# A change to a kernel

A Trainium2 kernel in Tile for eight cores. Each change is traced through the code before it is run; then its result is given, and at the end why.

## The reference

~~~python
import jax, jax.numpy as jnp
from jax import lax
import numpy as np
D_MODEL = 2048
BATCH = 1
SEQ = 256
DEPTH = 2
CHUNK = 64
N_MIXERS = 2
POOL_WINDOWS = (2, 4, 8, 16)
N_POOL_GROUPS = len(POOL_WINDOWS)
POOL_GROUP_DIM = D_MODEL // N_POOL_GROUPS
HGRN_EXPAND = 128
HGRN_HEADS = D_MODEL // HGRN_EXPAND
HGRN_DK = HGRN_EXPAND
HGRN_DV = D_MODEL // HGRN_HEADS
D_FF = -(-8 * D_MODEL // (3 * 256)) * 256
N_MOD = 6
EPS = 1e-6
kernel_name = 'hybrid_pool_hgrn2_adaln_trunk'
def rms_norm(x, gain):
    xf = x.astype(jnp.float32)
    y = xf * lax.rsqrt(jnp.mean(xf * xf, axis=-1, keepdims=True) + EPS)
    return (y * gain.astype(jnp.float32)).astype(x.dtype)
def pool_mixer(h, w_group, chan_scale):
    B, S, D = h.shape
    hg = h.astype(jnp.float32).reshape(B, S, N_POOL_GROUPS, POOL_GROUP_DIM)
    cs = jnp.cumsum(hg, axis=1)
    pos = jnp.arange(1, S + 1, dtype=jnp.float32)
    outs = []
    for g, w in enumerate(POOL_WINDOWS):
        csg = cs[:, :, g]
        lo = jnp.concatenate([jnp.zeros((B, w, POOL_GROUP_DIM), jnp.float32), csg[:, :S - w]], axis=1)
        mean = (csg - lo) / jnp.minimum(pos, float(w))[None, :, None]
        outs.append(mean - hg[:, :, g])
    d = jnp.stack(outs, axis=2).astype(h.dtype)
    y = jnp.einsum('bsgc,gcd->bsgd', d, w_group).reshape(B, S, D)
    return y * chan_scale
def hgrn_lower_bounds(lb_params):
    p = jax.nn.softmax(lb_params.astype(jnp.float32), axis=0)
    return jnp.cumsum(p, axis=0) - p[0]
def hgrn2_mixer(h, w_in, w_out, out_norm_gain, lower_bound):
    B, S, D = h.shape
    nc = S // CHUNK
    proj = h @ w_in
    q, f_pre, v, g_out = jnp.split(proj, 4, axis=-1)
    f = lower_bound + (1.0 - lower_bound) * jax.nn.sigmoid(f_pre.astype(jnp.float32))
    log_f = jnp.log(f)
    k = 1.0 - f
    def to_chunks(t, dh):
        return t.astype(jnp.float32).reshape(B, nc, CHUNK, HGRN_HEADS, dh).transpose(1, 0, 3, 2, 4)
    qc = to_chunks(q, HGRN_DK)
    kc = to_chunks(k, HGRN_DK)
    vc = to_chunks(v, HGRN_DV)
    bc = jnp.cumsum(to_chunks(log_f, HGRN_DK), axis=3)
    mask = jnp.tril(jnp.ones((CHUNK, CHUNK), dtype=bool))
    def step(state, xs):
        q_c, k_c, v_c, b_c = xs
        diff = b_c[:, :, :, None, :] - b_c[:, :, None, :, :]
        decay = jnp.exp(jnp.where(mask[:, :, None], diff, -jnp.inf))
        scores = jnp.einsum('bhtd,bhsd,bhtsd->bhts', q_c, k_c, decay)
        o = (jnp.einsum('bhts,bhsv->bhtv', scores, v_c)
             + jnp.einsum('bhtd,bhdv->bhtv', q_c * jnp.exp(b_c), state))
        b_end = b_c[:, :, -1, :]
        state = (state * jnp.exp(b_end)[..., None]
                 + jnp.einsum('bhsd,bhsv->bhdv', k_c * jnp.exp(b_end[:, :, None, :] - b_c), v_c))
        return state, o
    state0 = jnp.zeros((B, HGRN_HEADS, HGRN_DK, HGRN_DV), jnp.float32)
    _, o = lax.scan(step, state0, (qc, kc, vc, bc))
    o = o.transpose(1, 0, 3, 2, 4).reshape(B, S, HGRN_HEADS, HGRN_DV)
    o = o * lax.rsqrt(jnp.mean(o * o, axis=-1, keepdims=True) + EPS)
    o = o.reshape(B, S, D) * out_norm_gain.astype(jnp.float32) * jax.nn.silu(g_out.astype(jnp.float32))
    return o.astype(h.dtype) @ w_out
def swiglu(h, w_in, w_out):
    a, b = jnp.split(h @ w_in, 2, axis=-1)
    return (jax.nn.silu(a) * b) @ w_out
def setup_float32(seed: int = 0) -> dict:
    key = jax.random.key(0)
    ks = jax.random.split(key, 16)
    n_pool = (DEPTH + 1) // 2
    n_hgrn = DEPTH // 2
    D, G = D_MODEL, POOL_GROUP_DIM
    nrm = jax.random.normal
    f32 = jnp.float32
    return {
        'x': nrm(ks[0], (BATCH, SEQ, D), f32),
        'c': nrm(ks[1], (BATCH, D), f32),
        'norm_mix_gain': 1.0 + 0.02 * nrm(ks[2], (DEPTH, D), f32),
        'norm_ffn_gain': 1.0 + 0.02 * nrm(ks[3], (DEPTH, D), f32),
        'w_ada': 0.5 * D ** -0.5 * nrm(ks[4], (DEPTH, D, N_MOD * D), f32),
        'b_ada': 0.02 * nrm(ks[5], (DEPTH, N_MOD * D), f32),
        'pool_w': G ** -0.5 * nrm(ks[6], (n_pool, N_POOL_GROUPS, G, G), f32),
        'pool_scale': 1.0 + 0.02 * nrm(ks[7], (n_pool, D), f32),
        'hgrn_w_in': D ** -0.5 * nrm(ks[8], (n_hgrn, D, 4 * D), f32),
        'hgrn_w_out': D ** -0.5 * nrm(ks[9], (n_hgrn, D, D), f32),
        'hgrn_norm_gain': 1.0 + 0.02 * nrm(ks[10], (n_hgrn, D), f32),
        'hgrn_lb': 1.0 + 0.1 * nrm(ks[11], (DEPTH, D), f32),
        'w_ffn_in': D ** -0.5 * nrm(ks[12], (DEPTH, D, 2 * D_FF), f32),
        'w_ffn_out': D_FF ** -0.5 * nrm(ks[13], (DEPTH, D_FF, D), f32),
        'final_gain': 1.0 + 0.02 * nrm(ks[14], (D,), f32),
    }
def reference_float32(x, c, norm_mix_gain, norm_ffn_gain, w_ada, b_ada, pool_w, pool_scale,
              hgrn_w_in, hgrn_w_out, hgrn_norm_gain, hgrn_lb, w_ffn_in, w_ffn_out, final_gain):
    lower_bounds = hgrn_lower_bounds(hgrn_lb)
    cond = jax.nn.silu(c)
    for layer in range(DEPTH):
        mod = cond @ w_ada[layer] + b_ada[layer]
        sh_m, sc_m, g_m, sh_f, sc_f, g_f = jnp.split(mod[:, None, :], N_MOD, axis=-1)
        h = rms_norm(x, norm_mix_gain[layer]) * (1.0 + sc_m) + sh_m
        j = layer // N_MIXERS
        if layer % N_MIXERS == 0:
            y = pool_mixer(h, pool_w[j], pool_scale[j])
        else:
            y = hgrn2_mixer(h, hgrn_w_in[j], hgrn_w_out[j], hgrn_norm_gain[j],
                            lower_bounds[layer].astype(jnp.float32))
        x = x + g_m * y
        h = rms_norm(x, norm_ffn_gain[layer]) * (1.0 + sc_f) + sh_f
        x = x + g_f * swiglu(h, w_ffn_in[layer], w_ffn_out[layer])
    return rms_norm(x, final_gain)
_drawn_inputs = setup_float32
def setup_float32(seed=0):
    import zlib
    import numpy as np
    out = dict(_drawn_inputs(seed))
    spreads = {}
    factors = {'norm_mix_gain': 5.737,
     'norm_ffn_gain': 6.68,
     'pool_scale': 8.0,
     'hgrn_norm_gain': 8.0,
     'hgrn_lb': 3.54,
     'final_gain': 2.781}
    for name, (base, spread) in spreads.items():
        noise = np.random.default_rng([zlib.crc32(name.encode()), seed]).standard_normal(out[name].shape)
        drawn = base * np.exp(spread * noise) if base else spread * noise
        out[name] = __import__('jax').numpy.asarray(drawn.astype(out[name].dtype))
    for name, factor in factors.items():
        out[name] = (out[name] * factor).astype(out[name].dtype)
    return out
def setup_inputs():
    return {k: jnp.asarray(v).astype(jnp.bfloat16) for k, v in setup_float32(0).items()}
def reference(**inputs):
    out = reference_float32(**{k: v.astype(jnp.float32) for k, v in inputs.items()})
    return jax.tree.map(lambda v: v.astype(jnp.bfloat16), out)
~~~

## The kernel

This version passes the check below.

~~~python
import numpy as np
import ml_dtypes
from concourse import mybir, bass
F32 = mybir.dt.float32
BF = mybir.dt.bfloat16
ALU = mybir.AluOpType
ACT = mybir.ActivationFunctionType
AX = mybir.AxisListType
EPS = 1e-6
NL = 8
LEVELS = (64, 32, 16, 8, 4, 2, 1)
def input_shard_spec():
    return {"w_ffn_out": (None, ("core_a", "core_b", "hbm"), None)}
def _bf(a):
    return np.ascontiguousarray(a).astype(ml_dtypes.bfloat16)
def _pool_table():
    pm = np.zeros((4, 256, 256), np.float32)
    for g, w in enumerate((2, 4, 8, 16)):
        for t in range(256):
            n = min(t + 1, w)
            pm[g, t - n + 1 : t + 1, t] = 1.0 / n
            pm[g, t, t] -= 1.0
    return pm.reshape(4, 2, 128, 256).transpose(0, 2, 1, 3)
def _decay_tables():
    m = np.zeros((128, 9, 128), np.float32)
    mask = np.zeros((128, 9, 128), np.float32)
    for l, h in enumerate(LEVELS):
        for t in range(128):
            b0 = (t // (2 * h)) * 2 * h
            mid = b0 + h
            if t >= mid:
                m[mid : t + 1, 1 + l, t] = 1.0
                mask[b0:mid, 1 + l, t] = 1.0
            else:
                m[t + 1 : mid, 1 + l, t] = 1.0
    for t in range(128):
        m[t + 1 :, 0, t] = 1.0
        m[: t + 1, 8, t] = 1.0
        mask[t, 0, t] = mask[t, 8, t] = 1.0
    return m.reshape(128, 9 * 128), mask.reshape(128, 9 * 128)
def kernel(tc, ins, outs):
    import contextlib
    with contextlib.ExitStack() as ctx:
        _kernel(tc, ins, outs, ctx)
def _kernel(tc, ins, outs, ctx):
    nc = tc.nc
    V, S, T = nc.vector, nc.scalar, nc.tensor
    out = outs[0]
    ET = mybir.EngineType
    def bc(ap, n):
        return ap.unsqueeze(1).to_broadcast([ap.shape[0], n, ap.shape[1]])
    m_np, mask_np = _decay_tables()
    c_id = nc.inline_tensor(_bf(np.eye(128)), name="c_id")
    c_idf = nc.inline_tensor(np.eye(128, dtype=np.float32), name="c_idf")
    c_m = nc.inline_tensor(_bf(m_np), name="c_m")
    c_mask = nc.inline_tensor(_bf(mask_np), name="c_mask")
    c_pool = nc.inline_tensor(_bf(_pool_table()), name="c_pool")
    p_s = nc.sync.partition_id()
    p_a = nc.scalar.partition_id()
    grp_s, grp_a = p_s // 2, p_a // 2
    P = ctx.enter_context(tc.sbuf_pool(name="P", bufs=1))
    W = ctx.enter_context(tc.sbuf_pool(name="W", bufs=1))
    AD = ctx.enter_context(tc.sbuf_pool(name="AD", bufs=6))
    T2 = ctx.enter_context(tc.sbuf_pool(name="T2", bufs=2))
    T1 = ctx.enter_context(tc.sbuf_pool(name="T1", bufs=1))
    PS = ctx.enter_context(tc.psum_pool(name="PS", bufs=6))
    PX = ctx.enter_context(tc.psum_pool(name="PX", bufs=2))
    def pt(shape, dt, name):
        return P.tile(shape, dt, name=name)
    def acc(shape, name):
        return PS.tile(shape, F32, name=name, tag="acc")
    def aux(shape, name):
        return PX.tile(shape, F32, name=name, tag="aux")
    rst0 = pt([128, 8, 2], F32, "rst0")
    rsc = pt([128, 8, 2], F32, "rsc")
    rx = [[pt([128, 8, 2, 129 - h], BF, f"rx{e}{h}") for h in range(2)] for e in range(2)]
    rx.append(rx[0])
    rs = [[pt([128, 8, 1], F32, f"rs{e}{h}") for h in range(2)] for e in range(3)]
    ra = [[pt([128, 8, 2, 128], BF, f"ra{h}") for h in range(2)]] * 2
    rf = [pt([128, 8, 258], BF, f"rf{h}") for h in range(2)]
    rab = [ra[1][1][:].rearrange("p r a f -> p (r a f)")[:, 1024 * i : 1024 * i + 1024].rearrange("p (r a f) -> p r a f", r=8, a=1) for i in range(2)]
    flat = [rst0, rsc] + rx[0] + rx[1] + [t for e in rs for t in e] + ra[0] + rf
    cc = ctx.enter_context(tc.collective(replica_groups=[list(range(8))], shared_outs=[t[:] for t in flat], sems=23))
    next_sem = iter(cc.sems)
    ctx.enter_context(tc.manual_schedule(engines={ET.PE, ET.SP, ET.Activation, ET.DVE, ET.Pool}))
    def gather(dst, src):
        pat = "R p f -> S p R f" if len(dst.shape) == 3 else "R p a f -> S p R a f"
        sem = next(next_sem)
        inc = cc.remote_dma_broadcast_einops(dst[:], src[:], remote_sem=sem, repeat=pat)
        cc.wait_inc(sem, inc, acquire=[dst[:]])
    def alltoall(dst, src):
        sem = next(next_sem)
        inc = cc.remote_dma_broadcast_einops(dst[:], src[:], remote_sem=sem, rearrange="R p S a f -> S p R a f")
        cc.wait_inc(sem, inc, acquire=[dst[:]])
    idb = pt([128, 128], BF, "idb")
    idf = pt([128, 128], F32, "idf")
    onesb = pt([128, 128], BF, "onesb")
    onesf = pt([128, 128], F32, "onesf")
    mm = pt([128, 9 * 128], BF, "mm")
    mask = pt([128, 9, 128], BF, "mask")
    pm = pt([128, 2, 256], BF, "pm")
    rows_c = pt([16, 128], BF, "rows_c")
    rows_p = pt([14, 256], BF, "rows_p")
    rows_q = pt([6, 256], BF, "rows_q")
    xo = pt([128, 2, 256], BF, "xo")
    fgr = pt([128, 256], BF, "fgr")
    scr = AD.tile([128, 16, 256], BF, name="scr", tag="ada")
    xg = scr[:, 0:4, :].rearrange("p a f -> p (a f)").rearrange("p (t f) -> p t f", t=2)
    xn = scr[:, 4:8, :].rearrange("p a f -> p (a f)").rearrange("p (t f) -> p t f", t=2)
    wpool = scr[:, 8:12, :]
    dT = scr[:, 12:16, :]
    V.memset(onesb[:], 1.0)
    V.memset(onesf[:], 1.0)
    x = ins["x"]
    SL = S.dma_start
    own_a = bass.ds(p_a * 256, 256)
    SL(out=rows_c[:], in_=ins["c"][0, :].rearrange("(r f) -> r f", f=128))
    SL(out=idb[:], in_=c_id[:, :])
    SL(out=xo[:], in_=x[0, :, own_a].rearrange("(t p) f -> p t f", p=128))
    warmt = pt([128, 1], F32, "warmt")
    S.activation(warmt[:], onesf[:, 0:1], ACT.Silu)
    SL(out=rows_p[0:12, :], in_=ins["b_ada"][:, :].flatten().rearrange("(m f) -> m f", f=2048)[:, own_a])
    SL(out=rows_p[12:14, :], in_=ins["norm_mix_gain"][:, own_a])
    SL(out=pm[:], in_=c_pool[bass.ds(grp_a, 1), :, :, :].rearrange("o p t f -> p (o t) f"))
    ps = aux([128, 16], "psc")
    T.matmul(ps[:], lhsT=rows_c[:], rhs=idb[0:16, 0:16], start=True, stop=True)
    cond = pt([128, 16], BF, "cond")
    S.activation(cond[:], ps[:], ACT.Silu)
    st0 = pt([128, 2], F32, "st0")
    for t in range(2):
        junk = T1.tile([128, 256], BF, name="junk0", tag="junk0")
        S.activation(junk[:], xo[:, t, :], ACT.Square, accum_out=st0[:, t : t + 1])
    gather(rst0, st0)
    SL(out=rows_q[0:1, :], in_=ins["pool_scale"][:, own_a])
    SL(out=rows_q[1:2, :], in_=ins["hgrn_norm_gain"][:, own_a])
    SL(out=rows_q[2:4, :], in_=ins["norm_ffn_gain"][:, own_a])
    SL(out=rows_q[4:6, :], in_=ins["hgrn_lb"][:, own_a])
    SL(out=idf[:], in_=c_idf[:, :])
    DEPTH = 3
    loads = []
    def L(out, in_):
        i = nc.sync.dma_start(out=out, in_=in_)
        i = getattr(i, "ins", i)
        if len(loads) >= DEPTH:
            tc.add_manual_dep(i, loads[-DEPTH].name,
                              mybir.DependencyInfo(mybir.DependencyClass.Sync, mybir.DependencyReason.DATA), reason="bound the queue")
        loads.append(i)
    def load_sq(src, name):
        t = AD.tile([128, 16, 256], BF, name=name, tag="ada")
        for a, b in ((0, 5), (5, 10), (10, 16)):
            L(t[:, a:b, :], src[128 * a : 128 * b].rearrange("(k p) f -> p k f", p=128))
        return t
    def load_ada(l, n):
        return load_sq(ins["w_ada"][l, :, bass.ds(p_s * 256 + n * 2048, 256)], f"ada{l}{n}")
    def load_wi(l, q):
        t = W.tile([128, 2, 1408], BF, name=f"wi{l}_{q}", tag=f"wi{q}")
        src = ins["w_ffn_in"][l, q * 256 : (q + 1) * 256, :]
        def cols(c0, n):
            return src[:, bass.ds(p_s * 704 + c0, n)].rearrange("(k p) f -> p k f", p=128)
        L(t[:, :, 0:704], cols(0, 704))
        nc.sync.dma_start(out=t[:, :, 704:768], in_=cols(5632 + 640, 64))
        L(t[:, :, 768:1408], cols(5632, 640))
        return t
    wot = []
    def load_wo(l):
        wot.append(W.tile([128, 2048], BF, name=f"wot{l}", tag="wot"))
        wo = []
        for q in range(4):
            t = W.tile([128, 5, 512], BF, name=f"wo{l}_{q}", tag=f"wo{q}")
            src = ins["w_ffn_out"][l, :, q * 512 : (q + 1) * 512]
            L(t[:, 0:3, :], src[0:384, :].rearrange("(k p) f -> p k f", p=128))
            L(t[:, 3:5, :], src[384:640, :].rearrange("(k p) f -> p k f", p=128))
            if q == 0:
                L(wot[l][0:64, :], ins["w_ffn_out"][l, 640:704, :])
            wo.append(t)
        return wo
    def load_h(j):
        return load_sq(ins["hgrn_w_in"][0, :, bass.ds(p_s * 256 + 2048 * j, 256)], f"whin{j}")
    ada = {}
    L(xg, x[0, :, bass.ds(grp_s * 512, 512)].rearrange("(t p) f -> p t f", p=128))
    ada[1] = load_ada(0, 1)
    ada[2] = load_ada(0, 2)
    L(wpool, ins["pool_w"][0, bass.ds(grp_s, 1), :, bass.ds((p_s % 2) * 256, 256)].rearrange("o (k p) f -> p (o k) f", p=128))
    ada[4] = load_ada(0, 4)
    ada[3] = load_ada(0, 3)
    wi0 = [load_wi(0, q) for q in range(8)]
    wo0 = load_wo(0)
    ada[5] = load_ada(0, 5)
    ada[7] = load_ada(1, 1)
    ada[6] = load_ada(1, 0)
    whin = {1: load_h(1), 0: load_h(0)}
    L(mm[:], c_m[:, :])
    whin[2] = load_h(2)
    L(mask[:], c_mask[:, :].rearrange("p (l f) -> p l f", l=9))
    whin[3] = load_h(3)
    ada[8] = load_ada(1, 2)
    ada[10] = load_ada(1, 4)
    whout = load_sq(ins["hgrn_w_out"][0, :, bass.ds(p_s * 256, 256)], "whout")
    ada[9] = load_ada(1, 3)
    wi1 = [load_wi(1, q) for q in range(8)]
    wo1 = load_wo(1)
    ada[11] = load_ada(1, 5)
    L(fgr[:], ins["final_gain"][bass.ds(p_s * 256, 256)].partition_broadcast(128))
    modt = pt([128, 12, 2], F32, "modt")
    par = pt([128, 20, 2], F32, "par")
    def matvec(n):
        ps = aux([128, 2], f"mv{n}")
        for j in range(2):
            for k in range(16):
                T.matmul(ps[:, j : j + 1], lhsT=ada[n][:, k, j * 128 : (j + 1) * 128], rhs=cond[:, k : k + 1],
                         start=(k == 0), stop=(k == 15))
        V.tensor_add(modt[:, n, :], ps[:], par[:, n, :])
    I32 = mybir.dt.int32
    def rstd(o, i, n, w=1, E=V):
        hf = T2.tile([128, 2], F32, name="nh", tag="nh")
        a = T2.tile([128, 2], F32, name="na", tag="na")
        hf, a = hf[:, 0:w], a[:, 0:w]
        E.tensor_scalar(hf, i, 0.5 / n, 0.5 * EPS, op0=ALU.mult, op1=ALU.add)
        E.tensor_scalar(o.bitcast(I32), hf.bitcast(I32), -0.5, 0x5F3759DF - (1 << 22), op0=ALU.mult, op1=ALU.add)
        if E is V:
            for _ in range(2):
                for i in range(w):
                    c = slice(i, i + 1)
                    E.scalar_tensor_tensor(a[:, c], o[:, c], hf[:, c], o[:, c], op0=ALU.mult, op1=ALU.mult)
                for i in range(w):
                    c = slice(i, i + 1)
                    E.scalar_tensor_tensor(o[:, c], a[:, c], 1.5, o[:, c], op0=ALU.subtract, op1=ALU.mult)
            return
        for _ in range(2):
            E.tensor_tensor(a, o, o, op=ALU.mult)
            E.tensor_tensor(a, a, hf, op=ALU.mult)
            E.tensor_scalar(a, a, 1.5, None, op0=ALU.subtract)
            E.tensor_tensor(o, a, o, op=ALU.mult)
    def warm(n):
        ps = aux([128, 128], "warm")
        for i in range(n):
            T.matmul(ps[:], lhsT=onesb[:], rhs=onesb[:], start=True, stop=True)
    ps = aux([128, 2, 14], "psp")
    for s_ in range(2):
        T.matmul(ps[:, s_, :], lhsT=rows_p[:, s_ * 128 : (s_ + 1) * 128], rhs=idb[0:14, 0:14], start=True, stop=True)
    V.tensor_copy(par[:, 0:14, :].rearrange("p r s -> p s r"), ps[:])
    xT = [pt([128, 2, 256], F32, f"xT{i}") for i in range(2)] * 2
    for ct in range(2):
        ps = acc([128, 256], "psxo")
        for t in range(2):
            T.matmul(ps[:, t * 128 : (t + 1) * 128], lhsT=xo[:, t, ct * 128 : (ct + 1) * 128], rhs=idb[:], start=True, stop=True)
        V.tensor_copy(xT[0][:, ct, :], ps[:])
    matvec(1)
    s0o = pt([128, 2], F32, "s0o")
    V.scalar_tensor_tensor(s0o[:], modt[:, 1, :], 1.0, par[:, 12, :], op0=ALU.add, op1=ALU.mult)
    gather(rsc, s0o)
    ss0 = pt([128, 2], F32, "ss0")
    r0 = pt([128, 2], F32, "r0")
    V.tensor_reduce(ss0[:], rst0[:].rearrange("p r t -> p t r"), axis=AX.X, op=ALU.add)
    rstd(r0[:], ss0[:], 2048.0, 2)
    for t in range(2):
        V.tensor_scalar(xn[:, t, :], xg[:, t, :], r0[:, t : t + 1], None, op0=ALU.mult)
    warm(20)
    psd = []
    for ct in range(4):
        ps = acc([128, 256], "psd")
        for t in range(2):
            T.matmul(ps[:], lhsT=xn[:, t, ct * 128 : (ct + 1) * 128], rhs=pm[:, t, :], start=(t == 0), stop=(t == 1))
        psd.append(ps)
    s0 = pt([128, 2, 2], F32, "s0")
    S.copy(s0[:], rsc[:, bass.ds(grp_a * 2, 2), :])
    for ct in range(4):
        V.tensor_scalar(dT[:, ct, :], psd[ct][:], s0[:, ct // 2, ct % 2 : ct % 2 + 1], None, op0=ALU.mult)
    ps = aux([128, 2, 6], "psq")
    for s_ in range(2):
        T.matmul(ps[:, s_, :], lhsT=rows_q[:, s_ * 128 : (s_ + 1) * 128], rhs=idb[0:6, 0:6], start=True, stop=True)
    V.tensor_copy(par[:, 14:20, :].rearrange("p r s -> p s r"), ps[:])
    matvec(2)
    g0 = pt([128, 2], F32, "g0")
    V.tensor_mul(g0[:], modt[:, 2, :], par[:, 14, :])
    for ot in range(2):
        ps = acc([128, 256], "psy")
        for ct in range(4):
            T.matmul(ps[:], lhsT=wpool[:, ct, ot * 128 : (ot + 1) * 128], rhs=dT[:, ct, :], start=(ct == 0), stop=(ct == 3))
        V.scalar_tensor_tensor(xT[1][:, ot, :], ps[:], g0[:, ot : ot + 1], xT[0][:, ot, :], op0=ALU.mult, op1=ALU.add)
    def scale_of(n, gain):
        s_ = pt([128, 2], F32, f"scale{n}")
        V.scalar_tensor_tensor(s_[:], modt[:, n, :], 1.0, par[:, gain, :], op0=ALU.add, op1=ALU.mult)
        return s_
    def send_x(e, xt, s_, shn, h):
        sl = slice(h * 128, h * 128 + 128)
        pay = T1.tile([128, 2, 129 - h], BF, name=f"pay{e}{h}", tag=f"pay{h}")
        for ct in range(2):
            V.tensor_scalar(pay[:, ct, 0:128], xt[:, ct, sl], s_[:, ct : ct + 1], None, op0=ALU.mult)
        if h == 0:
            V.tensor_copy(pay[:, :, 128], modt[:, shn, :])
        gather(rx[e][h], pay)
        sq = T1.tile([128, 2, 128], BF, name="sq", tag=f"sq{h}")
        S.activation(sq[:], xt[:, :, sl], ACT.Square)
        def stats():
            ps = aux([128, 1], "psst")
            for ct in range(2):
                T.matmul(ps[:], lhsT=sq[:, ct, :], rhs=onesb[:, 0:1], start=(ct == 0), stop=(ct == 1))
            stt = T1.tile([128, 1], F32, name=f"stt{e}{h}", tag=f"stt{h}")
            V.tensor_copy(stt[:], ps[:])
            gather(rs[e][h], stt)
        return stats
    def rstat(e, h):
        r = pt([128, 1], F32, f"r{e}{h}")
        sr = pt([128, 1], F32, f"sr{e}{h}")
        E = V if (e, h) in ((0, 0), (0, 1), (1, 0), (2, 1)) else nc.gpsimd
        rv = rs[e][h][:].rearrange("p r o -> p (r o)")
        if E is V:
            V.tensor_reduce(sr[:], rv, axis=AX.X, op=ALU.add)
        else:
            t4 = T2.tile([128, 4], F32, name="t4", tag="t4")
            E.tensor_tensor(t4[:], rv[:, 0:4], rv[:, 4:8], op=ALU.add)
            E.tensor_tensor(t4[:, 0:2], t4[:, 0:2], t4[:, 2:4], op=ALU.add)
            E.tensor_tensor(sr[:], t4[:, 0:1], t4[:, 1:2], op=ALU.add)
        rstd(r[:], sr[:], 2048.0, 1, E)
        dg = T1.tile([128, 128], F32, name="dg", tag=f"dg{h}")
        E.tensor_scalar(dg[:], idf[:], r[:], None, op0=ALU.mult)
        return dg
    def rbcast(dg, h):
        ps = aux([128, 128], "psR")
        T.matmul(ps[:], lhsT=onesf[:], rhs=dg[:], start=True, stop=True)
        R = T1.tile([128, 128], F32, name=f"R{h}", tag=f"R{h}")
        S.copy(R[:], ps[:])
        return R
    class Ffn:
        def __init__(self, l, e, wi, wo):
            self.l, self.e, self.wi, self.wo = l, e, wi, wo
            self.bias = pt([128, 6, 2], F32, f"bias{l}")
            self.u, self.R, self.ps, self.snd = {}, {}, {}, {}
            self.late = None
        def start(self, h):
            if h == 0:
                nc.gpsimd.memset(wot[self.l][64:128, :].bitcast(F32), 0.0)
            self.u[h] = T2.tile([128, 6, 128], BF, name=f"u{self.l}{h}", tag="et")
            V.memset(self.u[h][64:128, 5, :], 0.0)
        def bank(self, h, j):
            n = 129 - h
            self.ps[h, j] = acc([128, 2, n] if j < 5 else [128, n], f"psf{h}")
        def mms(self, h, j, k0, k1, first=True):
            ps = self.ps[h, j]
            for k in range(k0, k1):
                rhs = rx[self.e][h][:, k // 2, k % 2, :]
                w = self.wi[k // 2][:, k % 2, :]
                if j < 5:
                    for ab in range(2):
                        T.matmul(ps[:, ab, :], lhsT=w[:, ab * 768 + j * 128 : ab * 768 + j * 128 + 128], rhs=rhs, start=(k == 0 and ab == 0 and first), stop=(k == 15 and ab == 1), skip_group_check=True)
                else:
                    T.matmul(ps[:], lhsT=w[:, 640:768], rhs=rhs, start=(k == 0), stop=(k == 15))
        def evac(self, h, j):
            ps, R, bias, u = self.ps[h, j], self.R[h], self.bias, self.u[h]
            m = 128 if j < 5 else 64
            t = T2.tile([128, 2, 128], F32, name="tf", tag="tf")
            if j < 5:
                if h == 0:
                    V.tensor_copy(bias[:, j, :], ps[:, :, 128])
                V.tensor_tensor(t[:], ps[:, :, 0:128], bc(R[:], 2), op=ALU.mult)
            else:
                for ab in range(2):
                    lo = 64 * ab
                    if h == 0:
                        V.tensor_copy(bias[0:64, 5, ab : ab + 1], ps[lo : lo + 64, 128:129])
                    V.tensor_tensor(t[0:64, ab, :], ps[lo : lo + 64, 0:128], R[lo : lo + 64, :], op=ALU.mult)
            sg = T2.tile([128, 128], F32, name="sg", tag="sg")
            S.activation(sg[0:m], t[0:m, 0, :], ACT.Silu, bias=bias[0:m, j, 0:1])
            self.flush()
            self.late = lambda: V.scalar_tensor_tensor(u[0:m, j, :], t[0:m, 1, :], bias[0:m, j, 1:2], sg[0:m], op0=ALU.add, op1=ALU.mult)
        def flush(self):
            if self.late:
                self.late()
                self.late = None
        def tile(self, h, j):
            self.bank(h, j)
            self.mms(h, j, 0, 16)
        def out(self, h, q, mid=None, act=None):
            self.flush()
            if q == 0:
                self.snd[h] = T1.tile([128, 8, 2, 128], BF, name=f"snd{self.l}{h}", tag="snd")
            ps = acc([128, 4, 128], f"pso{h}")
            u = self.u[h]
            for o in range(4):
                for k in range(4):
                    T.matmul(ps[:, o, :], lhsT=self.wo[q][:, k, o * 128 : (o + 1) * 128], rhs=u[:, k, :], start=(k == 0 and o == 0), stop=False, skip_group_check=True)
            if mid:
                mid()
            for o in range(4):
                c0 = q * 512 + o * 128
                T.matmul(ps[:, o, :], lhsT=self.wo[q][:, 4, o * 128 : (o + 1) * 128], rhs=u[:, 4, :], start=False, stop=False, skip_group_check=True)
                T.matmul(ps[:, o, :], lhsT=wot[self.l][:, c0 : c0 + 128], rhs=u[:, 5, :], start=False, stop=True, skip_group_check=True)
            dst = self.snd[h][:, 2 * q : 2 * q + 2, :, :].rearrange("p a b f -> p (a b) f")
            if act is None:
                act = q % 2 == 1
            if act:
                S.copy(dst, ps[:])
            else:
                V.tensor_copy(dst, ps[:])
            if q == 3:
                alltoall(ra[self.l][h], self.snd[h])
        def out_ct(self, h, ct, r0, r1, act):
            self.flush()
            if ct == 0 and r0 == 0:
                self.snd[h] = T1.tile([128, 2, 8, 1, 128], BF, name=f"snd{self.l}{h}", tag="snd")
            ps = acc([128, r1 - r0, 128], f"pso{h}")
            u = self.u[h]
            for r in range(r0, r1):
                c0 = (2 * r + ct) * 128
                for k in range(5):
                    T.matmul(ps[:, r - r0, :], lhsT=self.wo[c0 // 512][:, k, c0 % 512 : c0 % 512 + 128], rhs=u[:, k, :], start=(k == 0), stop=False)
                T.matmul(ps[:, r - r0, :], lhsT=wot[self.l][:, c0 : c0 + 128], rhs=u[:, 5, :], start=False, stop=True)
            dst = self.snd[h][:, ct, r0:r1, 0, :]
            if act:
                S.copy(dst, ps[:])
            else:
                V.tensor_copy(dst, ps[:])
            if r1 == 8:
                alltoall(rab[ct], self.snd[h][:, ct])
    def ffn_red(h, xi, xo_, g_):
        ps = aux([128, 2, 128], f"psr{h}")
        for s_ in range(8):
            T.matmul(ps[:], lhsT=idb[:], rhs=ra[0][h][:, s_, :, :], start=(s_ == 0), stop=(s_ == 7))
        sl = slice(h * 128, h * 128 + 128)
        for ct in range(2):
            V.scalar_tensor_tensor(xo_[:, ct, sl], ps[:, ct, :], g_[:, ct : ct + 1], xi[:, ct, sl], op0=ALU.mult, op1=ALU.add)
    matvec(4)
    sf0 = scale_of(4, 16)
    matvec(3)
    stats = [send_x(0, xT[1], sf0, 3, h) for h in range(2)]
    for s_ in stats:
        s_()
    warm(20)
    f0 = Ffn(0, 0, wi0, wo0)
    dgs = [rstat(0, h) for h in range(2)]
    f0.start(0)
    f0.start(1)
    for j in range(6):
        f0.bank(0, j)
    pair = aux([128, 2, 2, 128], "pair")
    f0.ps[1, 0], f0.ps[1, 1] = pair[:, 0], pair[:, 1]
    for q in range(8):
        for j in range(6):
            f0.mms(0, j, 2 * q, 2 * q + 2)
            if q == 7:
                f0.evac(0, j)
        if q >= 1:
            for j in range(2):
                f0.mms(1, j, 0 if q == 1 else 2 * q, 2 * q + 2, first=(j == 0))
        if q == 2:
            f0.R = {h: rbcast(dgs[h], h) for h in range(2)}
    f0.evac(1, 0)
    f0.evac(1, 1)
    for j in range(2, 5):
        f0.tile(1, j)
        f0.evac(1, j)
    for q in range(4):
        f0.out(0, q)
    f0.tile(1, 5)
    f0.evac(1, 5)
    matvec(5)
    matvec(7)
    sm1 = scale_of(7, 13)
    ffn_red(0, xT[1], xT[2], modt[:, 5, :])
    matvec(6)
    f0.flush()
    stats = send_x(1, xT[2], sm1, 6, 0)
    f0.out(1, 0, stats)
    f0.out(1, 1)
    dg = rstat(1, 0)
    hb = pt([128, 4, 2], F32, "hb")
    hbh = pt([128, 4, 2], F32, "hbh")
    hbn = pt([128, 2], F32, "hbn")
    omh = pt([128, 2], F32, "omh")
    lbh = pt([128, 2], F32, "lbh")
    hng = pt([128, 2], F32, "hng")
    tiny = pt([128, 1], F32, "tiny")
    V.memset(tiny[:], 1e-30)
    dlb = pt([128, 2], F32, "dlb")
    V.tensor_sub(dlb[:], par[:, 19, :], par[:, 18, :])
    S.activation(dlb[:], dlb[:], ACT.Tanh, scale=0.5)
    V.tensor_scalar(omh[:], dlb[:], -0.25, 0.25, op0=ALU.mult, op1=ALU.add)
    V.tensor_scalar(lbh[:], dlb[:], 0.25, 0.75, op0=ALU.mult, op1=ALU.add)
    V.tensor_scalar(hng[:], par[:, 15, :], 0.5, None, op0=ALU.mult)
    kc = pt([128, 2, 128], BF, "kc")
    vts = [pt([128, 2, 128], BF, f"vt{h}") for h in range(2)]
    class Mix:
        def __init__(self, h):
            self.h, self.ps, self.z = h, {}, {}
            self.cross = 7 * h
        def proj(self, j, mid=None):
            ps = self.ps[j] = acc([128, 2, 129 - self.h], f"psh{self.h}")
            for hd in range(2):
                if mid and hd == 1:
                    mid()
                for k in range(16):
                    T.matmul(ps[:, hd, :], lhsT=whin[j][:, k, hd * 128 : (hd + 1) * 128], rhs=rx[1][self.h][:, k // 2, k % 2, :],
                             start=(k == 0), stop=(k == 15))
        def hbias(self, j):
            if self.h == 0:
                V.tensor_copy(hb[:, j, :], self.ps[j][:, :, 128])
                if j in (1, 3):
                    V.tensor_scalar(hbh[:, j, :], hb[:, j, :], 0.5, None, op0=ALU.mult)
                if j == 3:
                    V.tensor_mul(hbn[:], hb[:, 3, :], hng[:])
        def zed(self, j):
            if j != 1:
                self.hbias(j)
            z = self.z[j] = T1.tile([128, 2, 128], F32, name=f"z{j}", tag=f"z{j}")
            V.tensor_tensor(z[:], self.ps[j][:, :, 0:128], bc(self.R[:], 2), op=ALU.mult)
        def tanh(self, o, j):
            for hd in range(2):
                S.activation(o[:, hd, :], self.z[j][:, hd, :], ACT.Tanh, scale=0.5, bias=hbh[:, j, hd : hd + 1])
        def gate(self):
            self.zed(1)
            ef = T1.tile([128, 2, 128], F32, name="ef", tag="ef")
            self.tanh(ef, 1)
            for hd in range(2):
                V.tensor_scalar(ef[:, hd, :], ef[:, hd, :], omh[:, hd : hd + 1], lbh[:, hd : hd + 1], op0=ALU.mult, op1=ALU.add)
            self.lf = self.z[1]
            S.activation(self.lf[:], ef[:], ACT.Ln, bias=tiny[:])
            S.activation(warmt[:], onesf[:, 0:1], ACT.Exp)
            self.kb = T2.tile([128, 2, 128], BF, name="kb", tag="kb")
            V.tensor_scalar(self.kb[:], ef[:], -1.0, 1.0, op0=ALU.mult, op1=ALU.add)
        def qin(self):
            self.zed(0)
            self.qb = T2.tile([128, 2, 128], BF, name="qb", tag="qb")
            for hd in range(2):
                S.activation(self.qb[:, hd, :], self.z[0][:, hd, :], ACT.Identity, bias=hb[:, 0, hd : hd + 1])
        def vin(self):
            self.zed(2)
            self.vtb = T2.tile([128, 2, 128], BF, name="vtb", tag="vtb")
            for hd in range(2):
                S.activation(self.vtb[:, hd, :], self.z[2][:, hd, :], ACT.Identity, bias=hb[:, 2, hd : hd + 1])
        def vtrans(self):
            pv = aux([128, 2, 128], "pv")
            for hd in range(2):
                T.matmul(pv[:, hd, :], lhsT=self.vtb[:, hd, :], rhs=idb[:], start=True, stop=True)
            V.tensor_copy(vts[self.h][:], pv[:])
        def decay(self):
            hi = T1.tile([128, 2, 128], BF, name="hi", tag="hi")
            lo = T1.tile([128, 2, 128], BF, name="lo", tag="lo")
            ps2 = aux([128, 2, 128], "psl")
            for hd in range(2):
                T.transpose(ps2[:, hd, :], self.lf[:, hd, :], idf[:])
            V.tensor_copy(hi[:], ps2[:])
            V.tensor_sub(lo[:], ps2[:], hi[:])
            self.hl = (hi, lo)
        def decay2(self):
            self.et = []
            for hd in range(2):
                et = T2.tile([128, NL, 128], BF, name="et", tag="et")
                for b in range(2):
                    pe = acc([128, 512], "pe")
                    for i, w_ in enumerate(self.hl):
                        T.matmul(pe[:], lhsT=w_[:, hd, :], rhs=mm[:, 128 * self.h + 512 * b : 128 * self.h + 512 * b + 512], start=(i == 0), stop=(i == 1))
                    S.activation(et[:, 4 * b : 4 * b + 4, :].rearrange("p a f -> p (a f)"), pe[:], ACT.Exp)
                self.et.append(et)
        def outgate(self):
            self.zed(3)
            self.eg = T1.tile([128, 2, 128], F32, name="eg", tag="eg")
            self.tanh(self.eg, 3)
        def outgate2(self):
            self.gz, self.sg = self.z[3], self.eg
            for hd in range(2):
                S.activation(self.gz[:, hd, :], self.z[3][:, hd, :], ACT.Identity, scale=hng[:, hd : hd + 1], bias=hbn[:, hd : hd + 1])
        def outgate3(self):
            V.scalar_tensor_tensor(self.sg[:], self.eg[:], 1.0, self.gz[:], op0=ALU.add, op1=ALU.mult)
        def keys(self, hd):
            et = self.et[hd]
            if hd == 0:
                self.sm, self.sab, self.ke, self.qe, self.pss = [], [], [], [], {}
            ke = T2.tile([128, NL, 128], BF, name="ke", tag="ke")
            V.tensor_tensor(ke[:], et[:], bc(self.kb[:, hd, :], NL), op=ALU.mult)
            qe = T2.tile([128, NL, 128], BF, name="qe", tag="qe")
            V.tensor_tensor(qe[:], et[:], bc(self.qb[:, hd, :], NL), op=ALU.mult)
            self.ke.append(ke)
            self.qe.append(qe)
            if self.h == 0:
                V.tensor_copy(kc[:, hd, :], ke[:, self.cross, :])
        def scores(self, hd):
            ke, qe = self.ke[hd], self.qe[hd]
            self.pss[hd] = [acc([128, 4, 128], "pss") for b in range(2)]
            for l in range(8):
                pe = self.pss[hd][l // 4]
                if l != self.cross:
                    T.matmul(pe[:, l % 4, :], lhsT=ke[:, l, :], rhs=qe[:, l, :], start=True, stop=True)
                else:
                    T.matmul(pe[:, l % 4, :], lhsT=self.kb[:, hd, :], rhs=self.qb[:, hd, :], start=True, stop=True)
            if self.h == 1:
                pab = aux([128, 128], "pab")
                T.matmul(pab[:], lhsT=kc[:, hd, :], rhs=qe[:, 7, :], start=True, stop=True)
                sab = T2.tile([128, 128], BF, name="sab", tag="sab")
                S.copy(sab[:], pab[:])
                self.sab.append(sab)
        def masks(self, hd):
            sm = T2.tile([128, NL, 128], BF, name="sm", tag="sm")
            for b in range(2):
                V.tensor_tensor(sm[:, 4 * b : 4 * b + 4, :], self.pss[hd][b][:], mask[:, self.h + 4 * b : self.h + 4 * b + 4, :], op=ALU.mult)
            self.sm.append(sm)
        def mix(self):
            po = self.po = acc([128, 2, 128], f"po{self.h}")
            for hd in range(2):
                for l in range(8):
                    T.matmul(po[:, hd, :], lhsT=self.sm[hd][:, l, :], rhs=vts[self.h][:, hd, :], start=(l == 0), stop=(l == 7 and self.h == 0))
                if self.h == 1:
                    T.matmul(po[:, hd, :], lhsT=self.sab[hd][:], rhs=vts[0][:, hd, :], start=False, stop=True)
            ssn = self.ssn = T2.tile([128, 2], F32, name="ssn", tag="ssn")
            for hd in range(2):
                so = T1.tile([128, 128], F32, name="so", tag="so")
                S.activation(so[:], po[:, hd, :], ACT.Square, accum_out=ssn[:, hd : hd + 1])
        def norm(self):
            rn = T2.tile([128, 2], F32, name="rn", tag="rn")
            rstd(rn[:], self.ssn[:], 128.0, 2)
            self.on = T1.tile([128, 2, 128], BF, name="on", tag="on")
            for hd in range(2):
                S.activation(self.on[:, hd, :], self.po[:, hd, :], ACT.Copy, scale=rn[:, hd : hd + 1])
        def send(self):
            pn = aux([128, 2, 128], "pn")
            for hd in range(2):
                T.matmul(pn[:, hd, :], lhsT=self.on[:, hd, :], rhs=idb[:], start=True, stop=True)
            og8 = T1.tile([128, 258], BF, name=f"og{self.h}", tag=f"og{self.h}")
            V.memset(og8[:, 256:258], 0.0)
            V.tensor_tensor(og8[:, 0:256].rearrange("p (a f) -> p a f", a=2), pn[:], self.sg[:], op=ALU.mult)
            gather(rf[self.h], og8)
    def w_out(h):
        sl = slice(h * 128, h * 128 + 128)
        ps = aux([128, 2, 128], "pw")
        for ct in range(2):
            for k in range(16):
                T.matmul(ps[:, ct, :], lhsT=whout[:, k, ct * 128 : (ct + 1) * 128], rhs=rf[h][:, k // 2, (k % 2) * 128 : (k % 2) * 128 + 128], start=(k == 0), stop=(k == 15))
        for ct in range(2):
            V.scalar_tensor_tensor(xT[3][:, ct, sl], ps[:, ct, :], modt[:, 8, ct : ct + 1], xT[2][:, ct, sl], op0=ALU.mult, op1=ALU.add)
    A, B = Mix(0), Mix(1)
    A.proj(1)
    A.hbias(1)
    def gate_a():
        A.R = rbcast(dg, 0)
        A.gate()
    f0.out(1, 2, gate_a, act=False)
    f0.out(1, 3, act=False)
    A.proj(0, A.decay)
    A.qin()
    A.decay2()
    A.keys(0)
    A.keys(1)
    ffn_red(1, xT[1], xT[2], modt[:, 5, :])
    stats = send_x(1, xT[2], sm1, 6, 1)
    A.scores(0)
    A.scores(1)
    stats()
    dg = rstat(1, 1)
    A.masks(0)
    A.masks(1)
    A.proj(2)
    matvec(8)
    A.vin()
    A.proj(3, A.vtrans)
    A.outgate()
    A.mix()
    matvec(10)
    sf1 = scale_of(10, 17)
    A.outgate2()
    A.norm()
    A.outgate3()
    B.proj(1)
    B.R = rbcast(dg, 1)
    B.gate()
    B.proj(0, A.send)
    B.qin()
    B.proj(2, B.decay)
    B.vin()
    B.decay2()
    matvec(9)
    B.vtrans()
    B.keys(0)
    B.keys(1)
    w_out(0)
    stats = send_x(2, xT[3], sf1, 9, 0)
    B.scores(0)
    B.scores(1)
    stats()
    B.masks(0)
    B.masks(1)
    B.proj(3)
    B.outgate()
    B.mix()
    dgf = pt([128, 2, 128], BF, "dgf")
    f1 = Ffn(1, 2, wi1, wo1)
    ssf = pt([128, 2, 2], F32, "ssf")
    def final_sum(h, ct):
        sl = slice(h * 128, h * 128 + 128)
        ps = aux([128, 128], "psfin")
        T.matmul(ps[:], lhsT=xT[3][:, ct, sl], rhs=idf[:], start=True, stop=False)
        for s_ in range(8):
            T.matmul(ps[:], lhsT=rab[ct][:, s_, 0, :] if h else ra[1][h][:, s_, ct, :], rhs=dgf[:, ct, :], start=False, stop=(s_ == 7))
        if ct == 0:
            payf[h] = T1.tile([128, 258], BF, name=f"payf{h}", tag=f"og{h}")
        junk = T1.tile([128, 128], BF, name="junkf", tag="junk0")
        S.activation(junk[:], ps[:], ACT.Square, accum_out=ssf[:, h, ct : ct + 1])
        V.tensor_mul(payf[h][:, 128 * ct : 128 * ct + 128], ps[:], fgr[:, 128 * ct : 128 * ct + 128])
    payf = {}
    def final_send(h):
        pay, s2 = payf[h], pt([128, 1], F32, f"s2{h}")
        V.tensor_add(s2[:], ssf[:, h, 0:1], ssf[:, h, 1:2])
        V.tensor_copy(pay[:, 256:257], s2[:])
        V.tensor_sub(pay[:, 257:258], s2[:], pay[:, 256:257])
        gather(rf[h], pay)
    epst = pt([128, 1], F32, "epst")
    V.memset(epst[:], EPS)
    def finish(h):
        rr = pt([128, 1], F32, f"rr{h}")
        ss = pt([128, 1], F32, f"ss{h}")
        V.tensor_reduce(ss[:], rf[h][:, :, 256:258], axis=AX.XY, op=ALU.add)
        S.activation(ss[:], ss[:], ACT.Sqrt, bias=epst[:], scale=1.0 / 2048.0)
        V.reciprocal(rr[:], ss[:])
        of = AD.tile([128, 16, 256], BF, name=f"of{h}", tag="ada")
        for i, q in enumerate((nc.sync, nc.scalar)):
            V.tensor_scalar(of[:, 4 * i : 4 * i + 4, :], rf[h][:, 4 * i : 4 * i + 4, 0:256], rr[:], None, op0=ALU.mult)
            q.dma_start(out=out[0, h * 128 : (h + 1) * 128, 1024 * i : 1024 * i + 1024], in_=of[:, 4 * i : 4 * i + 4, :].rearrange("p r f -> p (r f)"))
    f1.start(0)
    for j in range(5):
        f1.bank(0, j)
    def part(q0, q1):
        for q in range(q0, q1):
            for j in range(5):
                f1.mms(0, j, 2 * q, 2 * q + 2)
    part(0, 1)
    B.outgate2()
    B.norm()
    S.activation(warmt[:], onesf[:, 0:1], ACT.Silu)
    B.outgate3()
    part(1, 2)
    B.send()
    dg = rstat(2, 0)
    part(2, 6)
    w_out(1)
    stats = send_x(2, xT[3], sf1, 9, 1)
    f1.R[0] = rbcast(dg, 0)
    part(6, 7)
    stats()
    for j in range(5):
        f1.mms(0, j, 14, 16)
        f1.evac(0, j)
    f1.tile(0, 5)
    f1.evac(0, 5)
    f1.flush()
    dg = rstat(2, 1)
    f1.start(1)
    f1.tile(1, 0)
    f1.tile(1, 1)
    f1.out(0, 0)
    f1.R[1] = rbcast(dg, 1)
    f1.evac(1, 0)
    f1.evac(1, 1)
    for q in range(1, 4):
        f1.out(0, q)
    for j in range(2, 6):
        f1.tile(1, j)
        f1.evac(1, j)
    matvec(11)
    f1.flush()
    S.activation(warmt[:], onesf[:, 0:1], ACT.Sqrt)
    for ct in range(2):
        V.tensor_scalar(dgf[:, ct, :], idf[:], modt[:, 11, ct : ct + 1], None, op0=ALU.mult)
    f1.out_ct(1, 0, 0, 4, True)
    f1.out_ct(1, 0, 4, 8, False)
    final_sum(0, 0)
    final_sum(0, 1)
    final_send(0)
    f1.out_ct(1, 1, 0, 4, True)
    f1.out_ct(1, 1, 4, 6, True)
    f1.out_ct(1, 1, 6, 8, False)
    finish(0)
    final_sum(1, 0)
    warm(20)
    final_sum(1, 1)
    final_send(1)
    finish(1)
~~~

## The check

Each version is built for the chip and then run in the instruction-level simulator with its race detector on. The run must end, and the outputs must be finite and agree with the reference within bounds. A version can fail by a data race, a semaphore race, a deadlock, NaN or inf, wrong values, a read of memory that it has not written, or a refusal by the build. The simulator fills memory that was never written with NaN and refuses most reads of bytes that still belong to an earlier tile. Tile gives a tile its slot at its first write; tiles of one tag take their slots in the order in which the code first writes them, while other ready work may be reordered; a deadlock over slots is found when the kernel is built. The race detector takes semaphore waits and drains, with what follows from them, as order. Queue order serves between TensorE's matmuls and transposes, except in the row-tile case below; on another engine it does not order a compute instruction's write after an earlier compute instruction's read, whatever the distance. It also counts as data races, when nothing orders them, two engines on one PSUM bank and 32-partition quadrant, reads included; two matmuls from different row tiles of one tiling mode into one bank and quadrant; and two Pool instructions in which different Q7 cores both read or both write the same 16 partitions, the cores being counted from each operand's start partition. A wait on an engine's compute instruction covers its earlier compute instructions. Most reads of SBUF or PSUM bytes last written under another tensor's name are refused, padding included.

## Change 1, to the kernel above

~~~diff
--- before.py
+++ after.py
@@ -345,7 +345,7 @@
                     for ab in range(2):
                         T.matmul(ps[:, ab, :], lhsT=w[:, ab * 768 + j * 128 : ab * 768 + j * 128 + 128], rhs=rhs, start=(k == 0 and ab == 0 and first), stop=(k == 15 and ab == 1), skip_group_check=True)
                 else:
-                    T.matmul(ps[:], lhsT=w[:, 640:768], rhs=rhs, start=(k == 0), stop=(k == 15))
+                    T.matmul(ps[:], lhsT=w[:, 640:768], rhs=rhs, start=(k == 0 and first), stop=(k == 15), skip_group_check=True)
         def evac(self, h, j):
             ps, R, bias, u = self.ps[h, j], self.R[h], self.bias, self.u[h]
             m = 128 if j < 5 else 64
@@ -431,25 +431,29 @@
     dgs = [rstat(0, h) for h in range(2)]
     f0.start(0)
     f0.start(1)
-    for j in range(6):
+    b0 = acc([128, 3, 129], "psf0")
+    f0.ps[0, 0], f0.ps[0, 5] = b0[:, 0:2], b0[:, 2]
+    for j in range(1, 5):
         f0.bank(0, j)
-    pair = aux([128, 2, 2, 128], "pair")
-    f0.ps[1, 0], f0.ps[1, 1] = pair[:, 0], pair[:, 1]
+    pair = [aux([128, 2, 2, 128], "pair"), acc([128, 2, 2, 128], "pair1")]
+    for j in range(4):
+        f0.ps[1, j] = pair[j // 2][:, j % 2]
     for q in range(8):
-        for j in range(6):
-            f0.mms(0, j, 2 * q, 2 * q + 2)
-            if q == 7:
+        for j in (0, 5, 1, 2, 3, 4):
+            f0.mms(0, j, 2 * q, 2 * q + 2, first=(j != 5))
+            if q == 7 and j:
+                if j == 5:
+                    f0.evac(0, 0)
                 f0.evac(0, j)
         if q >= 1:
-            for j in range(2):
-                f0.mms(1, j, 0 if q == 1 else 2 * q, 2 * q + 2, first=(j == 0))
+            for j in range(4):
+                f0.mms(1, j, 0 if q == 1 else 2 * q, 2 * q + 2, first=(j % 2 == 0))
         if q == 2:
             f0.R = {h: rbcast(dgs[h], h) for h in range(2)}
-    f0.evac(1, 0)
-    f0.evac(1, 1)
-    for j in range(2, 5):
-        f0.tile(1, j)
+    for j in range(4):
         f0.evac(1, j)
+    f0.tile(1, 4)
+    f0.evac(1, 4)
     for q in range(4):
         f0.out(0, q)
     f0.tile(1, 5)
@@ -457,12 +461,11 @@
     matvec(5)
     matvec(7)
     sm1 = scale_of(7, 13)
+    f0.out(1, 0)
     ffn_red(0, xT[1], xT[2], modt[:, 5, :])
     matvec(6)
-    f0.flush()
     stats = send_x(1, xT[2], sm1, 6, 0)
-    f0.out(1, 0, stats)
-    f0.out(1, 1)
+    f0.out(1, 1, stats)
     dg = rstat(1, 0)
     hb = pt([128, 4, 2], F32, "hb")
     hbh = pt([128, 4, 2], F32, "hbh")
@@ -628,29 +631,27 @@
         for ct in range(2):
             V.scalar_tensor_tensor(xT[3][:, ct, sl], ps[:, ct, :], modt[:, 8, ct : ct + 1], xT[2][:, ct, sl], op0=ALU.mult, op1=ALU.add)
     A, B = Mix(0), Mix(1)
+    f0.out(1, 2, act=False)
+    f0.out(1, 3, act=False)
     A.proj(1)
     A.hbias(1)
-    def gate_a():
-        A.R = rbcast(dg, 0)
-        A.gate()
-    f0.out(1, 2, gate_a, act=False)
-    f0.out(1, 3, act=False)
+    A.R = rbcast(dg, 0)
+    A.gate()
     A.proj(0, A.decay)
     A.qin()
     A.decay2()
     A.keys(0)
+    A.proj(2, lambda: ffn_red(1, xT[1], xT[2], modt[:, 5, :]))
+    A.scores(0)
+    stats = send_x(1, xT[2], sm1, 6, 1)
     A.keys(1)
-    ffn_red(1, xT[1], xT[2], modt[:, 5, :])
-    stats = send_x(1, xT[2], sm1, 6, 1)
-    A.scores(0)
+    A.masks(0)
+    matvec(8)
     A.scores(1)
     stats()
     dg = rstat(1, 1)
-    A.masks(0)
+    A.vin()
     A.masks(1)
-    A.proj(2)
-    matvec(8)
-    A.vin()
     A.proj(3, A.vtrans)
     A.outgate()
     A.mix()
@@ -661,22 +662,23 @@
     A.outgate3()
     B.proj(1)
     B.R = rbcast(dg, 1)
+    A.send()
     B.gate()
-    B.proj(0, A.send)
+    B.proj(0)
     B.qin()
     B.proj(2, B.decay)
     B.vin()
+    matvec(9)
     B.decay2()
-    matvec(9)
-    B.vtrans()
     B.keys(0)
-    B.keys(1)
     w_out(0)
     stats = send_x(2, xT[3], sf1, 9, 0)
+    B.keys(1)
+    B.vtrans()
     B.scores(0)
+    B.masks(0)
     B.scores(1)
     stats()
-    B.masks(0)
     B.masks(1)
     B.proj(3)
     B.outgate()
@@ -697,17 +699,15 @@
         V.tensor_mul(payf[h][:, 128 * ct : 128 * ct + 128], ps[:], fgr[:, 128 * ct : 128 * ct + 128])
     payf = {}
     def final_send(h):
-        pay, s2 = payf[h], pt([128, 1], F32, f"s2{h}")
-        V.tensor_add(s2[:], ssf[:, h, 0:1], ssf[:, h, 1:2])
-        V.tensor_copy(pay[:, 256:257], s2[:])
-        V.tensor_sub(pay[:, 257:258], s2[:], pay[:, 256:257])
+        pay = payf[h]
+        V.tensor_add(pay[:, 256:258].bitcast(F32), ssf[:, h, 0:1], ssf[:, h, 1:2])
         gather(rf[h], pay)
     epst = pt([128, 1], F32, "epst")
     V.memset(epst[:], EPS)
     def finish(h):
         rr = pt([128, 1], F32, f"rr{h}")
         ss = pt([128, 1], F32, f"ss{h}")
-        V.tensor_reduce(ss[:], rf[h][:, :, 256:258], axis=AX.XY, op=ALU.add)
+        V.tensor_reduce(ss[:], rf[h][:, :, 256:258].bitcast(F32), axis=AX.XY, op=ALU.add)
         S.activation(ss[:], ss[:], ACT.Sqrt, bias=epst[:], scale=1.0 / 2048.0)
         V.reciprocal(rr[:], ss[:])
         of = AD.tile([128, 16, 256], BF, name=f"of{h}", tag="ada")
~~~

### Trace

1. The hunks, in order.
 - `mms`, j == 5: `start=(k == 0 and first)`, with the group check skipped.
 - f0 opening: `b0` [128,3,129] F32 holds j=0 and j=5 of half 0. `pair` (aux) and `pair1` (acc) hold j=0..3 of half 1. The j order is 0,5,1,2,3,4.
 - Tail of f0: `tile(1, 4)` only. `out(1, 0)` moves ahead of `ffn_red(0, ...)`, and `stats` becomes the `mid` of `out(1, 1)`.
 - Mixer A: `out(1,2)` and `out(1,3)` come before `A.proj(1)`. `A.proj(2)` moves up with `ffn_red(1, ...)` inside it. Keys, scores, masks, matvec(8) and vin are reordered.
 - Mixer B: `A.send` before `B.gate`; matvec(9), keys, vtrans and masks are reordered.
 - Final: the sum of squares travels as one fp32 in columns 256:258 by `bitcast(F32)`; tile `s2` is gone.

2. Does b0 fit one bank? 3 × 129 × 4 = 1548 bytes, under 2048. Each pair tile is 2·2·128·4 = 2048 bytes, exactly one bank. `acc` has six slots: b0, banks 1..4 and pair1 make six. `aux` has two: pair, plus one for `psR`. At q == 2 the two `rbcast` calls take psR twice; each is released by `S.copy(R[:], ps[:])`, so the second waits only for a copy that nothing later blocks. The slots suffice.

3. Do the accumulation bits work with two groups in b0?
 - q=0, j=0, k=0, ab=0 has start True and clears the whole bank's bits, as the Trainium skill's PSUM page says of `first_mm`.
 - ab=1 finds clear bits on columns 129..257 and overwrites; k=1 adds.
 - j=5 then runs with first=False. At k=0 columns 258..386 are still clear, so it overwrites, and k=1 adds.
 - q=3: no start anywhere in b0, all add. q=7: k=14 and 15 add.
 - The j=5 matmul never starts, so it cannot wipe j=0's sums. lhsT `w[:, 640:768]` has 128 columns, so all four quadrants are covered by both groups.

 The same test for half 1: at q=1, j=0 runs k=0..3 with a start at k=0, and j=1 runs k=0..3 with none, onto clear columns. j=2 starts pair1 and j=3 does not. At q=2 they run k=4,5. Values are right.

4. Can VectorE read b0 while TensorE writes it? At q=7, j=0 does its matmuls and skips evacuation because `if q == 7 and j`. Then j=5 does its own, and only after that come `evac(0, 0)` and `evac(0, 5)`. All writes to b0 precede both reads in program order, and Tile orders a bank's pairs across engines. In `evac` ScalarE reads only `t` and `bias`, both in SBUF. For pair and pair1, `evac(1, j)` comes after the q loop; `tile(1, 4)` takes another acc slot. No conflict appears.

5. Shapes in `evac`: for j=0, `b0[:, 0:2]` gives [128,2,129], and `ps[:, :, 128]` is the bias column. For j=5, `b0[:, 2]` is [128,129], and `ps[lo : lo + 64, 128:129]` stays inside it. Biases are written by `evac(0, j)` before `evac(1, j)` reads them, j=5 included, since `tile(1, 5)` is later. The `late` lambda is flushed by the next evac, and the pending `t` needs two "tf" slots, which T2 has.

6. The removed `f0.flush()`: is u[1][:, 5] written before use? `out` begins with `self.flush()`, and `out(1, 0)` is now the first call after `evac(1, 5)`. That closes it. `snd` has one slot: the VectorE copy in `out(1, 0)` must wait until half 0's alltoall has been read out. That send was issued in `out(0, 3)` and depends on nothing later here, so no cycle forms.

7. Cross-core order: each wait must follow the matching send on every core. `stats` is sent within `out(1, 1)`, then `rstat(1, 0)` waits. `alltoall` leaves in `out(1, 3)`, then `ffn_red(1, ...)` waits inside `A.proj(2)`. The second stats send precedes `rstat(1, 1)`. `A.send` precedes `w_out(0)`. All hold. The placement of ready signals is not printed; nothing is claimed of it.

8. Mixer A slots in acc: ps[2] is live from `A.proj(2)` until `A.vin`. scores(0) adds two, which masks(0) frees, and scores(1) adds two. Even with none freed that is five of six. `ffn_red` inside proj(2) uses aux, so its start does not touch proj's bank. `masks(0)` follows scores(0), and sm is appended in order 0,1. `A.scores(0)` needs only ke[0] and qe[0], from `A.keys(0)`. `vtb` is written by `A.vin` before `A.vtrans` in proj(3).

9. Does the "ada" tag, six slots, still drain? The first eight tiles (scr to ada6) are released before the mixer, so ada[8] and ada[10], thirteenth and fourteenth, fit. whout needs a ninth release: matvec(8). ada[9] needs a tenth: matvec(10), which precedes the new matvec(9). ada[11] needs whin[1] done, at `B.proj(1)`. No reordered reader waits behind a load that needs it.

10. Mixer B: `A.send` reads `on` (norm) and `sg` (outgate3), both before it; B's own `eg` comes later. matvec(9) precedes `send_x(2, ..., 9, 0)`, which copies `modt[:, 9]`. `B.vtrans` precedes `B.mix`. `B.masks(0)` follows `B.scores(0)`; pss needs at most four slots. The two "et" slots are free, as A.keys ended earlier and u[1]'s last reader, `out(1, 3)`, precedes A.decay2.

11. The fp32 payload: byte offset 512, row pitch 516 bytes, both multiples of 4, so `pay[:, 256:258].bitcast(F32)` is [128,1]. `rf[h][:, :, 256:258].bitcast(F32)` is [128,8,1] with step 129. The reduction sums eight fp32 values, as the high and low halves did before, more exactly. Both columns are written under the tile's own name before `gather`.

12. Is there danger in the bf16 view the gather carries? The low half of an fp32 sum is arbitrary, and about one in 256 reads as a bf16 NaN or inf pattern. Over 2048 values several are expected. A DMA with equal dtypes moves bytes, and no compute engine reads these columns as bf16: `finish` scales only `0:256`, and this layer's w_out slices stop at 256. Whether the simulator inspects DMA payloads for NaN is not printed, so this stays a residual doubt.

13. Weighing: the shared banks, slots, cross-core order and loads all close. The riskiest new access is j=5 accumulating in b0 without a start; it is closed by j=0's `start=(k == 0 and ab == 0 and first)` running first in that bank. The residual doubt is E, from the fp32 bits in a bf16 payload. The forecast is that the version passes.

Verdict before the run: it passes the check (chance of passing: 73 in 100).

### Result

The version produced NaN or inf.

~~~text
concourse.bass_interp.WorkerFailure: Worker process crashed during simulation: 4 (exit code 1), 5 (exit code -15)
Worker 4 raised bass_rust.NonfiniteError: payf0_2975 has 1 nan elements, 0.0030281007751937986%
(The other workers' errors are in this exception's `raised`, and on stderr.)
~~~

## Trying a fix

Step 12 left this open: `payf0_2975` is half 0's `pay`, and 1 of its 128 × 258 = 33024 bf16 elements is the message's percentage. `bitcast(F32)` put a NaN pattern there. The repair tried here is to supply finite bf16 columns whose sum keeps the precision, for both halves.

~~~diff
--- before.py
+++ after.py
@@ -701,5 +701,6 @@
     def final_send(h):
         pay = payf[h]
-        V.tensor_add(pay[:, 256:258].bitcast(F32), ssf[:, h, 0:1], ssf[:, h, 1:2])
+        V.tensor_add(pay[:, 256:257], ssf[:, h, 0:1], ssf[:, h, 1:2])
+        V.scalar_tensor_tensor(pay[:, 257:258], ssf[:, h, 0:1], ssf[:, h, 1:2], pay[:, 256:257], op0=ALU.add, op1=ALU.subtract)
         gather(rf[h], pay)
     epst = pt([128, 1], F32, "epst")
@@ -708,5 +709,5 @@
         rr = pt([128, 1], F32, f"rr{h}")
         ss = pt([128, 1], F32, f"ss{h}")
-        V.tensor_reduce(ss[:], rf[h][:, :, 256:258].bitcast(F32), axis=AX.XY, op=ALU.add)
+        V.tensor_reduce(ss[:], rf[h][:, :, 256:258], axis=AX.XY, op=ALU.add)
         S.activation(ss[:], ss[:], ACT.Sqrt, bias=epst[:], scale=1.0 / 2048.0)
         V.reciprocal(rr[:], ss[:])
~~~

Column 256 becomes the rounded sum and column 257 the remainder, both ordinary finite bf16 values, so the payload holds no NaN pattern. `finish` adds sixteen values as the passing kernel did. The tile `s2` stays gone and no slot is added. The new instruction reads column 256 after its write on the same engine, which Tile orders. What remains is a fault later in the run that the crash hid. Chance of passing: 87 in 100.

The patched version passed the check.

The run confirms that two ordinary bf16 columns clear the NaN and that the reordered rest passes the check; the patched version was not run on a chip. The patch keeps the NaN patterns out of the payload in both halves, where the check finds them. It mends nothing that a chip would meet: the bytes of the fp32 word were only copied and read back as fp32, so the patch does no more than meet the check. It gives up the single fp32 word and its one instruction, though `s2` stays gone. No other printed tile that is sent carries fp32 bits under a BF declaration. The two hunks were tested only together.

## Why change 1 failed

The deciding rule is read from the message: its count is over bf16 elements, so `payf0` is judged in the dtype of the view that reads it, here bf16 because `gather` reads `src[:]` without a bitcast, whatever view wrote it. The instruction at which it is judged is not named; likely it is the `gather` of `payf0`. Before the change, `V.tensor_copy(pay[:, 256:257], s2[:])` and the `V.tensor_sub` after it rounded each part to bf16, so a finite sum gave two finite columns.

On a chip only the checker objects: the gather carries bf16 to bf16, which is a plain copy, and `finish` reads the pair back as fp32, while the other compute reads stop at column 256.

The trace in hindsight. Step 12 reached the place and the arithmetic: "about one in 256 reads as a bf16 NaN or inf pattern. Over 2048 values several are expected." It then argued only from what hardware does with the bytes ("A DMA with equal dtypes moves bytes") and left the checker's view as "a residual doubt". Step 13 put that doubt below a pass, though the hazard was close to certain for any check that looks at the bytes in the dtype of the view through which `gather` reads them.

The printed code gave the hint: `payf` is declared BF, `gather` sends the whole of `pay[:]` as bf16, and the passing kernel sent a rounded sum and a remainder, never a raw fp32. The check also lists "NaN or inf" as a failure of its own, apart from "wrong values".

Step 11 was right on alignment and on the value read back, but tested only the fp32 view. Step 8 is wrong that `A.scores(0)` "needs only ke[0] and qe[0]": at the `cross` level it multiplies `self.kb[:, hd, :]` by `self.qb[:, hd, :]`. Both are written earlier, in `A.gate` and `A.qin`, so the slip does no harm. The recounted numbers of steps 2, 3 and 9 hold, and the patched version, which keeps those hunks, passed without showing a second fault.

To carry over. When a change packs fp32 bits into a bf16 tile through `bitcast`, read each half as bf16 and estimate how often its exponent bits are all ones. If the tile is then sent or read in its declared dtype, expect the simulator to report NaN even where the bytes are only copied.
